# A change to a kernel

A Trainium2 kernel in raw Bass. Each change is traced through the code before it is run; then its result is given, and at the end why.

## The inputs

From the reference program:

~~~python
D_MODEL = 1024
BATCH = 1
SEQ = 256
DEPTH = 1
EPS = 1e-6
CONV_WIDTH = 4
N_BRANCHES = 3
GMLP_WIDTH = D_MODEL
GMLP_GROUPS = 8
GMLP_GROUP_DIM = GMLP_WIDTH // GMLP_GROUPS
GMLP_CHUNK = 128
LRU_WIDTH = D_MODEL
LRU_HEADS = 8
LRU_HEAD_DIM = LRU_WIDTH // LRU_HEADS
LRU_C = 8.0
SSD_WIDTH = D_MODEL
SSD_HEAD_DIM = 64
SSD_HEADS = SSD_WIDTH // SSD_HEAD_DIM
SSD_GROUPS = 4
SSD_HEADS_PER_GROUP = SSD_HEADS // SSD_GROUPS
SSD_STATE = 128
SSD_CHUNK = 128
SSD_CONV_DIM = SSD_WIDTH + 2 * SSD_GROUPS * SSD_STATE
MLP_HIDDEN = 4 * D_MODEL
GMLP_IN = 2 * GMLP_WIDTH
LRU_IN = 2 * LRU_WIDTH
SSD_IN = SSD_WIDTH + SSD_CONV_DIM + SSD_HEADS
GATE_IN = N_BRANCHES * D_MODEL
D_IN = GMLP_IN + LRU_IN + SSD_IN + GATE_IN
SPLIT_POINTS = (GMLP_IN,
                GMLP_IN + LRU_IN,
                GMLP_IN + LRU_IN + SSD_WIDTH,
                GMLP_IN + LRU_IN + SSD_WIDTH + SSD_CONV_DIM,
                GMLP_IN + LRU_IN + SSD_IN)
HEAD_DIM = 64
ATT_HEADS = 8
D_FF = 2816
def setup_inputs(seed=0):
    out = dict(first_inputs(seed))
    for name, value in second_inputs(seed + 1).items():
        if name != "x":
            out[name + "_2"] = value
    return out
def setup_inputs(seed=0):
    import zlib
    import numpy as np
    out = dict(_drawn_inputs(seed))
    spreads = {}
    factors = {'lru_b_r': 8.0,
     'lru_b_i': 6.653,
     'rwkv_w2_2': 2.798,
     'rwkv_k_k_2': 2.768,
     'rwkv_lnx_w_2': 3.679,
     'rwkv_lnx_b_2': 22.2,
     'ffn2_post_g_2': 3.543,
     'attn_out_g_2': 2.824,
     'rwkv_r_k_2': 2.892}
    for name, (base, spread) in spreads.items():
        noise = np.random.default_rng([zlib.crc32(name.encode()), seed]).standard_normal(out[name].shape)
        drawn = base * np.exp(spread * noise) if base else spread * noise
        out[name] = __import__('jax').numpy.asarray(drawn.astype(out[name].dtype))
    for name, factor in factors.items():
        out[name] = (out[name] * factor).astype(out[name].dtype)
    return out
~~~

## The kernel

This version passes the check below. Parts that the changes do not touch are left out, as marked.

~~~python
from contextlib import ExitStack
import numpy as np
import concourse.bass as bass
from concourse import mybir
F32 = mybir.dt.float32
F32R = mybir.dt.float32r
BF16 = mybir.dt.bfloat16
ALU = mybir.AluOpType
ACT = mybir.ActivationFunctionType
AX_X = mybir.AxisListType.X
P = 128
T = 256
# ... lines 13 to 27 left out
RC = 64
NRC = T // RC
# ... lines 30 to 55 left out
class Operand:
    def __init__(self, base, n, parts):
        self.base, self.n, self.free = base, n, 0
        self.hi, self.lo = parts
# ... lines 60 to 63 left out
        self.segs, self.mixed, self.tiles, self.rings, self.before = {}, {}, [], [], []
        self.last, self.turn = {}, 0
# ... lines 66 to 69 left out
        self.last[ring] = len(self.rings)
# ... lines 71 to 78 left out
        self.last, self.turn = {}, 1
# ... lines 80 to 108 left out
def plan():
# ... lines 110 to 133 left out
    p.seg("out_2", "w_out_2", 0, 8, "y_mix", by_token=True)
    ffn("ffn2")
    return p
OPERANDS = [("hn", 8, "A"), ("y_c", 8, "B0"), ("y_a", 8, "B1"), ("y_b", 8, "B0"), ("merged", 8, "A"),
            ("hn_mlp", 8, "B0"), ("mlp_hid", HIDDEN, "B1"), ("hn_ffn1", 8, "B0"), ("ffn1_hid", FF2, "B1"),
            ("hn_mix", 8, "A"), ("y_mix", 8, "A"), ("hn_ffn2", 8, "B0"), ("ffn2_hid", FF2, "B1")]
# ... lines 140 to 161 left out
    def do(self, ins):
        ins.then_inc(self.sem, 1)
        self.n += 1
    def settle(self, back=0):
        self.eng.wait_ge(self.sem, self.n - back)
SMALL_EVENTS = (
    "x_in x_half first_hi half_lo consts_in late_in lru_w_in step_v step_a sq rms_mm rms_sqrt hi_ready lo_ready tiles_used evacuated "
    "act_out op_ready set_up taps ssd_silu conv_done dt_mm dt_scaled sp_z sp_act dt_made rows_mm rows_made "
    "xs_tr xs_ev b_tr b_ev cb_mm cbm xdec st_mm st_ev rb_mm e_exp ex_exp mt ce y_mm y_ev "
    "yz gn_sq gn_mm gn_sqrt gn_inv gn_wide gn_done "
    "v_mm v_gelu v_mean v_sq v_var v_sqrt v_norm rs_turned gws mix_mm "
    "lru_conv ri_mm ri_sig gated_in lru_at lru_q lru_sqrt "
    "hid_t hid_hi acc_done tok_ev tok_sq tok_sd turned op_hi inv_h inv_wide mean_h h_root gains_in x_gained "
# ... lines 175 to 181 stand in the diff
def allocate(nc, ctx):
    k = Kit()
    k.nc = nc
    def sb(name, shape, dtype=F32):
        return ctx.enter_context(nc.sbuf_tensor(name, shape, dtype))
    raw_at = -(-nc.sbuf_base // 32) * 32
    k.raw = sb("raw_ring", [P, WRING, TILE])
    k.wlo = nc.alloc_sbuf_tensor_at("weight_lo", [P, WRING, TILE], F32R, offset=raw_at)
# ... lines 190 to 217 left out
    k.bank = [ctx.enter_context(nc.psum_tensor(f"bank{i}", [P, 512], F32)) for i in range(4)]
# ... lines 219 to 231 left out
    k.before = k.plan.before
    k.made, n = {}, 0
    for name, blocks, buf in OPERANDS:
        k.made[name] = Operand(n, blocks, k.operand[buf])
# ... lines 236 to 243 left out
    for name, _, buf in OPERANDS:
        k.made[name].free = last_use.get(buf, 0)
# ... lines 246 to 250 left out
    def region(start, blocks, width=T):
        return k.arena[:, start:start + blocks * width].rearrange("p (b t) -> p b t", b=blocks)
# ... lines 253 to 290 left out
    k.gain_rows = [k.arena[:, at_ + n * D:at_ + (n + 1) * D] for at_ in (16432, 12336) for n in range(2)]
    k.hid = region(10288, 8)
    k.sg = k.t
    k.junk = region(14384, 4, 512)
    k.stack = sb("stacked_identity", [P, RC])
    k.us = region(0, 15)
    k.upad = region(3840, 15, T + 2)
    k.qk = region(7712, 8)
# ... lines 299 to 305 stand in the diff
    k.reset = k.arena[:, 10784:11808]
    k.turned = region(10784, 4)
    k.bv = region(1024, 4)
    k.by_sine = [region(tail + 10240, 4), k.bv]
    k.swapped = [region(6144, 4), k.turned]
    k.ia = region(11808, 8)
    k.lc = region(13856, 8)
    k.lx = region(15904, 8)
    k.en = region(17952, 8)
    k.kd = region(20000, 8)
    k.cb, k.aq = (k.arena[:, tail + at_:tail + at_ + 4096].rearrange("p (d c b w t) -> p d c b w t", d=2, c=NRC, b=AB, w=2)
                  for at_ in (4096, 8192))
    k.att_v = region(tail, NCH, 512)
    k.att_s = region(tail + 1024, 2, 512)
    k.att_p = region(tail + 2048, 2, 512)
    k.att_o = region(tail + 3072, NCH, 512)
    k.att_mask = region(22048, 2)
    units = lambda start: region(start, 8, RC)
    k.vtok = [k.arena[:, at_:at_ + 512].rearrange("p (b h v) -> p b h v", b=AB, h=2)
              for at_ in (4096, tail + 4096, 4608, tail + 4608)]
# ... lines 326 to 334 left out
    k.xs, k.sa, k.st = units(0), units(512), units(2048)
    k.ysq = k.arena[:, 2560:3072].rearrange("p (c b v) -> p c b v", b=AB, c=2)
    k.ytok = k.pre[:].rearrange("p c (b v) -> p c b v", b=AB)
    k.lora = k.arena[:, tail + 10240:tail + 11776].rearrange("p (w n) -> p w n", w=3)
# ... lines 339 to 387 left out
def in_halves(k, t):
    first = k.segs["out_2"].start + WRING
# ... lines 390 to 392 left out
def sync_program(k, sp, a, out):
# ... lines 394 to 397 left out
    for t, (dram, index, w) in enumerate(k.plan.tiles):
# ... lines 399 to 414 left out
        if in_halves(k, t):
            sp.dma_start(k.raw[0:HD, slot, 0:w], a[dram][index, 0:HD, 0:w]).then_inc(k.landed[slot], 16)
            sp.wait_ge(k.s["sa_mm"], NRC // 2 + 1 + t - k.segs["out_2"].start - WRING)
# ... lines 418 to 420 left out
    for i, (m, half) in enumerate(BY_TOKENS):
        cols = slice(512 * half, 512 * half + 512)
# ... lines 423 to 425 left out
def gpsimd_program(k, pool):
    def low_parts(first, last):
        for t in range(first, last):
            slot, w = t % WRING, k.widths[t]
            pool.wait_ge(k.s["hi_ready"], t + 1)
            for part in (slice(0, w // 2), slice(w // 2, w)):
                last = k.nc.gpsimd.tensor_tensor(k.wlo[:, slot, part], k.raw[:, slot, part],
                                                 k.whi[:, slot, part].bitcast(F32), ALU.subtract)
            last.then_inc(k.s["lo_ready"], 1)
# ... lines 435 to 448 stand in the diff
            pool.wait_ge(k.s["u_mm"], 10 * (j // 2 - 1) + 9 + j % 2)
        for d in (1, 0):
            rows = slice(HD * d, HD * d + HD)
            pool.wait_ge(k.s["z_ev"], 4 * j + 4 - 2 * d)
            k.nc.gpsimd.tensor_tensor(k.nt[j % 2][rows], k.z4[j][rows, d, :, :, 0, :].rearrange("p h b t -> p (h b) t"),
                                      k.stack[rows].unsqueeze(1).to_broadcast([HD, 8, RC]), ALU.add).then_inc(k.s["nt_in"], 1)
            pool.wait_ge(k.s["nt_in"], 2 * j + 2 - d)
# ... lines 456 to 462 stand in the diff
    low_parts(before_rwkv, ahead)
    pool.wait_ge(k.s["lo_ready"], ahead)
    first_inverse(2)
    first_inverse(3)
    low_parts(ahead, k.total)
def block_product(k, ps, slot, op, b, blocks):
    n = slice(b * P, (b + 1) * P)
# ... lines 470 to 488 left out
        last = block_product(k, k.product[n][:, 0:T], t % WRING, op, b, kt)
    last.then_inc(k.s["tiles_used"], 1)
def high_products(k, slot, op, ps, b):
    weights, mm = slice(b * P, (b + 1) * P), k.nc.tensor.matmul
# ... lines 493 to 510 left out
        last = low_product(k, 0, op, ps, b)
# ... lines 512 to 518 left out
        last = low_product(k, t, op, ps, b)
    last.then_inc(k.s["tiles_used"], 1)
def dense(k, pe, name, after=None, ahead=None):
    seg = k.segs[name]
    op = k.made[seg.operand]
# ... lines 524 to 531 left out
BY_TOKENS = ((0, 0), (0, 1), (1, 0), (1, 1))
BY_FEATURES = ((0, 0), (1, 0), (0, 1), (1, 1))
def token_half(x, m, inner_first=False):
    if not inner_first:
        return x[:, m * P:(m + 1) * P]
    return x[:, RC:3 * RC] if m == 0 else x.rearrange("p (c t) -> p c t", c=NRC)[:, 0:4:3, :]
def token_product(k, pe, t, op, j, n, order, ready=None):
    mm, slot, b = k.nc.tensor.matmul, t % WRING, j % KB
    pe.wait_ge(k.s["lo_ready"], t + 1)
    if ready is None:
        pe.wait_ge(k.s["op_ready"], op.base + j + 1)
    else:
        pe.wait_ge(k.s["y_inner"], ready)
    for m, half in order:
        tok = slice(m * P, (m + 1) * P)
        hi, lo = op.hi[:, b, tok], op.lo[:, b, tok]
        ps, cols = k.bank[2 * m + half][:], slice(512 * half, 512 * half + 512)
        mm(ps, hi, k.whi[:, slot, cols], start=j == 0, stop=False)
        mm(ps, lo, k.whi[:, slot, cols], start=False, stop=False)
        last = mm(ps, hi, k.wlo[:, slot, cols], start=False, stop=j == n - 1)
        if j == n - 1 and (m, half) != (1, 1):
            last.then_inc(k.s["acc_done"], 1)
    if order[-1] == (1, 1):
        last.then_inc(k.s["tiles_used"], 1)
# ... lines 556 to 570 left out
        last = turned(1, b, k.x_tok, k.ident, start=b % 4 < 2)
# ... lines 572 to 579 left out
        last = turned(1, b, k.f_tok, k.diag, stop=b % 4 >= 2, copied=False)
        if b % 4 >= 2:
            last.then_inc(k.s["turned"], 1)
def column_sums(k, src, blocks, bank, weights=None):
    for b in range(blocks):
        last = k.nc.tensor.matmul(bank, (weights or k.ones)[:], src[:, b, :], start=b == 0, stop=b == blocks - 1)
    return last
def tensor_program(k, pe):
# ... lines 588 to 592 left out
    first_tile(k, pe, k.made["hn"], k.product[xbc.slot][:, 0:T])
    for i in range(1, RING):
        highs_first(k, pe, i, k.made["hn"], k.product[xbc.slot + i][:, 0:T])
# ... lines 596 to 599 left out
    for i in range(RING, xbc.n):
        tile_product(k, pe, xbc.start + i, xbc.slot + i, k.made["hn"], KB)
# ... lines 602 to 604 left out
    op, ps = k.made["hn"], k.bank[1][0:16, 0:T]
# ... lines 606 to 608 left out
        last = mm(ps, k.wdt_lo[:, b, :], op.hi[:, b, :], start=False, stop=b == KB - 1)
# ... lines 610 to 618 left out
    def values(b, order):
        seg, op = k.segs["v"], k.made["hn"]
        slot = (seg.start + b) % WRING
        pe.wait_ge(s["lo_ready"], seg.start + b + 1)
        for m, half in order:
# ... lines 624 to 626 left out
            tok, cols, ps = slice(m * P, (m + 1) * P), slice(512 * half, 512 * half + 512), k.product[n][:]
# ... lines 628 to 634 left out
    for b in range(KB - 2):
        values(b, BY_TOKENS)
        dt_by_token(b)
    for two in (BY_TOKENS[0:2], BY_TOKENS[2:4]):
        for b in (KB - 2, KB - 1):
            values(b, two)
# ... lines 641 to 648 left out
    def cb(ch):
# ... lines 650 to 653 left out
        for g in range(GROUPS):
            tok = slice(ch * P, (ch + 1) * P)
# ... lines 656 to 664 left out
    def ssd_inputs(i):
# ... lines 666 to 672 left out
        elif i == 2:
# ... lines 674 to 676 left out
        elif i == 4:
            x_by_token(2)
            x_by_token(3)
        elif i == 5:
# ... lines 681 to 684 left out
        elif i == 6:
            cb(0)
            cb(1)
            rb(0)
    def rb(n):
        if n == 0:
            pe.wait_ge(s["rows_made"], 1)
        elif n == 1:
# ... lines 693 to 709 left out
    def head_pair(n):
# ... lines 711 to 717 left out
        elif n >= 2:
# ... lines 719 to 748 left out
    def mix(n):
        if n >= 2:
            pe.wait_ge(s["op_ready"], k.made["y_a"].base + 2 * n - 2)
# ... lines 752 to 764 left out
    def behind_branch_c(i):
# ... lines 766 to 770 left out
        elif i in (3, 5):
# ... lines 772 to 785 left out
    def last_rows(t, op, n, order):
        for banks in (order[0:2], order[2:3], order[3:4]):
            for i in range(2):
                token_product(k, pe, t + i, op, n - 2 + i, n, banks)
    def token_major(name, order):
        seg = k.segs[name]
        for b in range(seg.n - 2):
            token_product(k, pe, seg.start + b, k.made[seg.operand], b, seg.n, order)
        last_rows(seg.start + seg.n - 2, k.made[seg.operand], seg.n, order)
# ... lines 795 to 802 left out
    def mixed(name, order, scale_behind=None):
        m = k.mixed[name]
        op, hid = k.made[m.operand], k.made[m.hidden]
# ... lines 806 to 808 left out
        for kind, j in m.order[LEAD:]:
            t, slot = m.tile[kind, j], m.slot[kind, j]
            if kind == "down":
                if j == 0:
                    pe.wait_ge(s["evacuated"], m.slot[first] + LEAD)
                if j < n - 2:
                    token_product(k, pe, t, hid, j, n, order)
                elif j == n - 1:
# ... lines 817 to 826 left out
    mixed("ffn1", BY_TOKENS, 4)
# ... lines 828 to 835 left out
    both_rows = (slice(0, HD), slice(HD, P))
    def by_head(out, lhs, rhs, start=True, stop=True):
        for rows in (slice(0, HD), slice(HD, P)):
# ... lines 839 to 854 left out
    def behind_qk(i):
# ... lines 856 to 866 left out
        if i == 2:
            pe.wait_ge(s["lora_in"], 2)
            lora(2, k.us[:, 14, :], 2, (slice(0, P),)).then_inc(s["lora_mm"], 1)
# ... lines 870 to 878 left out
        if i == 7:
            pe.wait_ge(s["g_ev"], 1)
            pe.wait_ge(s["bonus_in"], 1)
            for b in range(AB):
                last = mm(k.bank[2 + b // 2][:, (b % 2) * T:(b % 2 + 1) * T], k.blk[:], k.bonus[:, b, :],
                          start=True, stop=True)
            last.then_inc(s["bonus_mm"], 1)
    dense(k, pe, "qk", after=behind_qk)
    def values_by_token(i):
        seg, op = k.segs["att_v"], k.made["hn_mix"]
# ... lines 889 to 893 left out
        for m in range(NCH):
            for part in range(2):
                b, cols = 2 * i + part, slice(512 * part, 512 * part + 512)
# ... lines 897 to 907 left out
    def scores(n):
        if n:
            pe.wait_ge(s["s_red"], 2 * n)
            pe.wait_ge(s["bc_ev"], 3)
# ... lines 912 to 914 left out
        for it in range(NCH):
            for i, bank in enumerate(k.score_banks):
                rows = slice(HD * i, HD * i + HD)
# ... lines 918 to 953 left out
    def attention_by_feature():
        pe.wait_ge(s["o_fin"], 1)
        pe.wait_ge(s["bc_ev"], 6)
        for b in range(AB):
            chunks = k.turn_bank[b // 2][:, (b % 2) * T:(b % 2 + 1) * T].rearrange("p (c t) -> p c t", c=NRC)
            for ch in range(NCH):
                last = k.nc.tensor.transpose(chunks[:, 1::2, :] if ch else chunks[:, 2::-2, :],
                                             k.att_o[:, ch, b * P:(b + 1) * P], k.ident[:])
        last.then_inc(s["o_tr"], 1)
    half = lambda n: slice(HD * n, HD * n + HD)
    chunk = lambda d, j: NRC - 1 - j if d else j
# ... lines 965 to 972 left out
    def chunk_products(j, d, banks):
        c_ = chunk(d, j)
        for b in range(AB):
            for h in range(2):
                last = mm(banks[h][:, b * P:(b + 1) * P], k.cb[half(h), d, c_, b].rearrange("p w t -> p (w t)"),
                          k.aq[half(h), d, c_, b].rearrange("p w t -> p (w t)"), start=True, stop=True)
        last.then_inc(s["aq_mm"], 1)
    def keys_by_token(j, banks):
        for d in range(2):
            for b in range(AB):
                last = k.nc.tensor.transpose(banks[d][:, b * P:(b + 1) * P],
                                             k.cb[:, d, chunk(d, j), b].rearrange("p w t -> p (w t)"), k.ident[:])
        last.then_inc(s["bc_mm"], 1)
    def values_window(n):
        bank = k.slots[1]
        pe.wait_ge(s["bc_ev"], 4)
        if n:
            pe.wait_ge(s["v_tok_ev"], n)
        for b in range(AB):
            if n == 0:
                for i, c_ in enumerate((3, 0)):
                    last = mm(bank[half(i), b * P:(b + 1) * P], k.us[:, 8 + b, c_ * RC:(c_ + 1) * RC], k.ident[:],
                              start=True, stop=True)
            else:
                first = (0, 0, RC, 2 * RC)[n]
                last = k.nc.tensor.transpose(bank[:, b * P:(b + 1) * P], k.us[:, 8 + b, first:first + P], k.ident[:])
        last.then_inc(s["v_tok_mm"], 1)
# ... lines 1000 to 1003 left out
    def level_left(j, level):
        pe.wait_ge(s["t_ev"], nth(j, level, 5))
        if level == 1:
            pe.wait_ge(s["z_ev"], (8, 8, 12, 14)[j])
            pe.wait_ge(s["bc_ev"], 2)
        per_unit(LANES[j % 2][1], k.nt[j % 2], k.tc[j % 2]).then_inc(s["u_mm"], 1)
# ... lines 1010 to 1017 left out
    def block_end(last):
        blocks[0] += 1
        last.then_inc(s["half_mm"], 1)
        return blocks[0]
    def product(bank, out, u, lhs, rows, rhs, start=False, stop=False):
        return mm(column(bank, u)[half(out)], lhs, rhs, start=start, stop=stop, skip_group_check=True)
    y_block = [0]
    def from_state(j):
# ... lines 1026 to 1029 left out
        x, y, z, aq, st = k.chain_bank, k.y_bank, k.z4[j], k.aq, k.st
# ... lines 1031 to 1053 left out
        if j:
            pe.wait_ge(s["half_mm"], x_block)
# ... lines 1056 to 1060 left out
        pe.wait_ge(s["half_mm"], y_block[0])
# ... lines 1062 to 1076 left out
    def to_state(j):
        pe.wait_ge(s["sa_ev"], j + 1)
        state, y, z, sa = k.chain_bank, k.y_bank, k.z4[j], k.sa
        if j + 1 < NRC:
# ... lines 1081 to 1090 left out
        pe.wait_ge(s["half_mm"], y_block[0])
# ... lines 1092 to 1096 left out
        if j + 1 < NRC:
            pe.wait_ge(s["half_mm"], s_block)
# ... lines 1099 to 1107 left out
        pe.wait_ge(s["half_mm"], y_block[0])
# ... lines 1109 to 1115 left out
    pe.wait_ge(s["cbaq_made"], 3)
    pe.wait_ge(s["cb_made"], 1)
    chunk_products(0, 1, LANES[0])
    pe.wait_ge(s["cb_made"], 2)
# ... lines 1120 to 1122 left out
    attention(3)
    pe.wait_ge(s["z_ev"], 2)
    chunk_products(1, 0, LANES[0])
    pe.wait_ge(s["z_ev"], 4)
    keys_by_token(0, LANES[1])
    weighted_values(0)
    pe.wait_ge(s["z_ev"], 6)
    keys_by_token(1, SPARE_BANKS)
# ... lines 1131 to 1140 stand in the diff
        level_left(0, level)
        level_left(1, level)
        attention(4 + 2 * level)
        if level < 5:
            values_window(level - 1)
        level_both(0, level)
        attention(5 + 2 * level)
        if level == 5:
            pe.wait_ge(s["s_red"], ATT_HEADS)
            pe.wait_ge(s["v_tok_ev"], 4)
# ... lines 1151 to 1155 left out
    pe.wait_ge(s["tt_ev"], nth(1, 5, 5))
    chunk_products(3, 1, LANES[1])
    attention(17)
    pe.wait_ge(s["z_ev"], 10)
    chunk_products(3, 0, SPARE_BANKS)
    attention(18)
    level_left(2, 1)
    from_state(0)
# ... lines 1164 to 1177 stand in the diff
        token_product(k, pe, out_2.start + j, k.made["y_mix"], j, out_2.n, BY_TOKENS[2 + half:3 + half])
    def feature_major(n):
        pe.wait_ge(s["y_norm"], n + 1)
        for b in range(AB):
            for i, c_ in enumerate(((1, 2), (0, 3))[n]):
                last = by_head(k.slots[n][:, b * P + i * RC:b * P + (i + 1) * RC], k.ytok[:, c_, b, :], k.stack[:])
        last.then_inc(s["y_fm"], 1)
# ... lines 1185 to 1194 stand in the diff
        elif level == 4:
            solve(1)
            attention_by_feature()
        else:
            to_state(1)
        level_both(2, level)
        level_both(3, level)
    half_row(0)
    half_row(1)
    from_state(2)
    solve(2)
# ... lines 1206 to 1214 stand in the diff
        half_row(n)
    inner_tokens(4)
    inner_tokens(5)
    feature_major(1)
    inner_tokens(6)
    inner_tokens(7)
    for half in range(2):
        for j in range(AB, out_2.n):
            outer_tokens(j, half)
    turn_stream(k, pe, MIX_P, slots_before("ffn2"))
    mixed("ffn2", BY_TOKENS, 3)
def vector_evacuate(k, v, name, write, first=0, last=None):
    seg = k.segs[name]
    last = seg.n if last is None else last
# ... lines 1229 to 1240 left out
def make_operand(k, v, steps, name, first, src, scalar=None):
    op = k.made[name]
# ... lines 1243 to 1264 left out
def conv(k, v, steps, piece, bank, src, dst, w, n_blocks, done):
# ... lines 1266 to 1274 left out
    v.sem_inc(k.s[done[0]], 1)
# ... lines 1276 to 1286 left out
def merged_sum(k, v, steps, gate):
    op = k.made["merged"]
    v.wait_ge(k.s["tiles_used"], op.free)
    def write(i, t, j, q, product):
# ... lines 1291 to 1295 left out
        by_chunk = lambda x: x.rearrange("p (c t) -> p c t", c=NRC)
        from_, hi, lo = by_chunk(product), by_chunk(op.hi[:, i, :]), by_chunk(op.lo[:, i, :])
        pairs = ((slice(0, 2), slice(2, None, -2)), (slice(2, 4), slice(1, None, 2)))
# ... lines 1299 to 1305 left out
        v.sem_inc(k.s["evacuated"], 1)
        v.sem_inc(k.s["op_ready"], 1)
    return write
def vector_program(k, v):
    s, c, nv = k.s, Small(k), k.nc.vector
    st = Steps(v, s["step_v"])
# ... lines 1312 to 1315 left out
    v.sem_inc(s["set_up"], 1)
    nv.memset(k.xbc_pad[:, :, 0:3], 0.0)
    v.wait_ge(s["consts_in"], 16)
    op = k.made["hn"]
# ... lines 1320 to 1326 left out
    for half, (high, low) in enumerate((("first_hi", "half_lo"), ("hi_ready", "lo_ready"))):
        v.wait_ge(s[high], 1)
        part = slice(512 * half, 512 * half + 512)
# ... lines 1330 to 1339 left out
    v.sem_inc(s["set_up"], 1)
# ... lines 1341 to 1376 left out
    v.sem_inc(s["sp_z"], 1)
# ... lines 1378 to 1380 left out
    v.sem_inc(s["dt_made"], 1)
# ... lines 1382 to 1404 left out
    v.sem_inc(s["dt_made"], 1)
# ... lines 1406 to 1416 left out
    v.sem_inc(s["dt_made"], 1)
# ... lines 1418 to 1470 left out
    def group_norm(half):
# ... lines 1472 to 1477 left out
        v.sem_inc(s["gn_done"], 1)
# ... lines 1479 to 1509 left out
    def halves(name, first, bank):
        op = k.made[name]
        if op.free:
            v.wait_ge(s["tiles_used"], op.free)
        two = bank[:].rearrange("p (b t) -> p b t", b=2)
        hi, lo = (x[:, first:first + 2, :] for x in (op.hi, op.lo))
        st.do(nv.tensor_copy(hi, two))
        st.settle()
        nv.tensor_tensor(lo, two, hi.bitcast(F32), ALU.subtract).then_inc(s["op_ready"], 2)
    def mixed_values(n):
        v.wait_ge(s["mix_mm"], n + 1)
        two, bank = slice(2 * n, 2 * n + 2), k.bank[n % 2]
# ... lines 1522 to 1527 left out
        st.do(nv.tensor_tensor(g2, g2, k.u[:, two, :], ALU.mult))
# ... lines 1529 to 1546 left out
    def lru(half, step):
        blocks = [slice(4 * half + 2 * n, 4 * half + 2 * n + 2) for n in range(2)]
        banks = k.bank[2 * half:2 * half + 2]
        wide = lambda x: x.rearrange("p b t -> p (b t)")
        st.settle()
        if step == 0:
            v.wait_ge(s["lru_at"], 3 * half + 3)
            st.do(nv.memset(k.a[:, 4 * half:4 * half + 4, 0:1], 0.0))
            for two, bank in zip(blocks, banks):
                last = nv.scalar_tensor_tensor(bank[:], wide(k.r[:, two, :]), 1.0, bank[:], ALU.add, ALU.mult)
            last.then_inc(s["lru_q"], 1)
        elif step == 1:
            v.wait_ge(s["gated_in"], KB)
            v.wait_ge(s["lru_sqrt"], half + 1)
            for two, bank in zip(blocks, banks):
                st.do(nv.tensor_tensor(bank[:], bank[:], wide(k.i[:, two, :]), ALU.mult))
        elif step == 2:
            for two, bank in zip(blocks, banks):
                st.do(nv.tensor_tensor_scan(bank[:], wide(k.a[:, two, :]), bank[:], 0.0, ALU.mult, ALU.add))
        elif step == 3:
            for two, bank in zip(blocks, banks):
                st.do(nv.tensor_tensor(bank[:], bank[:], wide(k.gt[:, two, :]), ALU.mult))
# ... lines 1569 to 1593 left out
    def lows_of(name, src, gain, b):
        op = k.made[name]
        nv.scalar_tensor_tensor(op.lo[:, b, :], src, gain, op.hi[:, b, :].bitcast(F32), ALU.mult,
                                ALU.subtract).then_inc(s["op_ready"], 1)
    def lows_of_turned(name, gain):
        v.wait_ge(s["tiles_used"], k.made[name].free)
# ... lines 1600 to 1619 left out
    def low_of_hidden(m, j):
        op = k.made[m.hidden]
# ... lines 1622 to 1626 left out
    def mlp():
        m, act = k.mixed["mlp"], k.act_before["mlp"]
        v.wait_ge(s["tiles_used"], k.made[m.hidden].free)
# ... lines 1630 to 1646 left out
    for m, half in BY_TOKENS:
        cols = slice(512 * half, 512 * half + 512)
# ... lines 1649 to 1668 left out
    def scaled_stream(j):
        if j < 4:
            m, half = BY_TOKENS[j]
            cols = slice(512 * half, 512 * half + 512)
# ... lines 1673 to 1676 left out
    def added(m, half):
        cols = slice(512 * half, 512 * half + 512)
# ... lines 1679 to 1681 left out
    def renew(p, row):
# ... lines 1683 to 1689 left out
        for i, (m, half) in enumerate(BY_TOKENS):
            v.wait_ge(s["tok_sq"], sums[0] + i + 1)
            if i < 3 or p not in RENEWED:
                st.do(weighted(m, slice(512 * half, 512 * half + 512)))
# ... lines 1694 to 1697 left out
            else:
                st.do(weighted(1, slice(512, 768)))
                inverse(1)
                nv.tensor_scalar(k.diag[:], k.ident[:], c.inv[:, 1:2], None, ALU.mult).then_inc(s["tok_ev"], 1)
                weighted(1, slice(768, 1024)).then_inc(s["tok_ev"], 1)
# ... lines 1703 to 1713 left out
    def ffn(kind, late=None):
        m, act = k.mixed[kind], k.act_before[kind]
        v.wait_ge(s["tiles_used"], k.made[m.hidden].free)
# ... lines 1717 to 1766 left out
    wide = lambda x: x.rearrange("p b t -> p (b t)")
    def decay_scan(d):
        x, o = wide(k.lw[:, 4 * d:4 * d + 4, :]), wide(k.lc[:, 4 * d:4 * d + 4, :])
# ... lines 1770 to 1775 left out
    def decay_before():
        st.settle()
        nv.tensor_tensor(wide(k.lx), wide(k.lc), wide(k.lw), ALU.subtract).then_inc(s["l_ex"], 1)
# ... lines 1779 to 1787 left out
        nv.reciprocal(kk_inv, kk_root).then_inc(s["kk_norm"], 1)
    def kk_applied():
        v.wait_ge(s["kk_norm"], 7)
        for n in range(2):
            last = nv.tensor_tensor(k.bank[n][:], wide(k.kk[:, 2 * n:2 * n + 2, :]), k.bank[n][:], ALU.mult)
        last.then_inc(s["kk_norm"], 1)
    def directed_keys(d):
        v.wait_ge(s["kd_in"], d + 1)
# ... lines 1796 to 1810 stand in the diff
        st.settle()
        v.wait_ge(s["r_scaled"], 1)
        st.do(nv.tensor_tensor(k.bonus[:], k.bonus[:], k.turned, ALU.mult))
        st.settle()
        v.sem_inc(s["bonus_in"], 1)
    def bonus_values():
        v.wait_ge(s["bonus_mm"], 1)
        v.wait_ge(s["k_swap"], 64)
# ... lines 1819 to 1826 stand in the diff
        v.wait_ge(s["lora_mm"], 3)
        v.wait_ge(s["q_swap"], 64)
        for d in range(2):
            for n in range(2):
                two = slice(4 * d + 2 * n, 4 * d + 2 * n + 2)
                last = nv.tensor_tensor(of_block(k.aq, d, 0)[:, 2 * n:2 * n + 2],
                                        by_chunk(k.bank[n][:].rearrange("p (b t) -> p b t", b=2)),
                                        by_chunk(k.lx[:, two, :]), ALU.mult)
        last.then_inc(s["kk_norm"], 1)
    def decayed_queries():
        v.wait_ge(s["decay_exp"], 3)
        for d in range(2):
            st.do(nv.tensor_tensor(of_block(k.aq, d, 1), by_chunk(k.us[:, 0:4, :]),
                                   by_chunk(k.lc[:, 4 * d:4 * d + 4, :]), ALU.mult))
        v.wait_ge(s["wt_made"], 2)
        v.wait_ge(s["kk_norm"], 9)
        st.settle()
        v.sem_inc(s["cbaq_made"], 1)
# ... lines 1845 to 1852 stand in the diff
    bc = lambda x, n: x.unsqueeze(1).to_broadcast([P, n, x.shape[-1]])
    def rotated_in_part(i, t, j, q, product):
        what, b = i // 4, i % 4
        st.do(nv.tensor_tensor(k.qk[:, i, :], product, k.pre[:, 0, :], ALU.mult))
        nv.tensor_tensor(k.by_sine[what][:, b, :], product, k.pre[:, 1, :], ALU.mult).then_inc(s["evacuated"], 1)
    def rope(what, first, n):
        blocks = slice(first, first + n)
# ... lines 1860 to 1866 left out
    for i, b in enumerate(RWKV_ORDER):
# ... lines 1868 to 1875 left out
        elif i == 11:
            decay_scan(1)
        elif i == 13:
            decay_before()
    shifted_sum(14)
    v.wait_ge(s["lora_mm"], 2)
    for i in range(12):
        if i < 8:
            vector_evacuate(k, v, "qk", rotated_in_part, i, i + 1)
        if i == 1:
            norm_columns()
            kk_floor()
# ... lines 1888 to 1893 stand in the diff
            bonus()
        elif i == 5:
            kk_applied()
            kk_and_a()
        elif i == 7:
            decayed_keys()
            decayed_queries()
        elif i == 9:
# ... lines 1902 to 1907 left out
    def attention_scores(h):
# ... lines 1909 to 1911 left out
        for it in range(NCH):
            row = slice(it * T, it * T + T)
# ... lines 1914 to 1945 left out
    def attention_lows():
        op = k.made["y_mix"]
        for b in range(AB):
            v.wait_ge(s["y_att_ev"], 2 * (b // 2) + 2)
# ... lines 1950 to 1957 left out
    def chunk_products(j, d, banks):
        v.wait_ge(s["aq_mm"], 2 * j + 2 - d)
        for h in range(2):
            nv.tensor_tensor(k.z4[j][:, d, h].rearrange("p b w t -> p b (w t)"), banks[h][:].rearrange("p (b n) -> p b n", b=AB),
                             k.edges[:, d:d + 1, :].to_broadcast([P, AB, P]), ALU.mult).then_inc(s["z_ev"], 1)
# ... lines 1963 to 1967 left out
    def level_left(j, level):
        v.wait_ge(s["u_mm"], nth(j, level, 5))
        nv.tensor_tensor(k.uc[j % 2], units(LANES[j % 2][1]), k.levels[:, level:level + 1, :].to_broadcast([P, 8, RC]),
                         ALU.mult).then_inc(s["u_ev"], 1)
# ... lines 1972 to 1983 left out
    def outputs(j):
        v.wait_ge(s["yy_mm"], j + 1)
        y = by_way(units(k.y_bank))
        o = (k.ytok[:, 0:4:3], k.ytok[:, 1:3], k.ytok[:, 2:0:-1], k.ytok[:, 3::-3])[j]
        if j < NRC // 2:
            nv.tensor_copy(o, y).then_inc(s["y_taken"], 1)
        else:
            v.wait_ge(s["y_taken"], NRC // 2)
            nv.tensor_tensor(o, y, o, ALU.add).then_inc(s["y_taken"], 1)
    def y_norm(n, stage):
# ... lines 1994 to 2002 left out
        elif stage == 1:
# ... lines 2004 to 2006 left out
        elif stage == 2:
# ... lines 2008 to 2021 left out
            st.do(nv.tensor_scalar(k.gout[:, b, :], k.gout[:, b, :], col(k, "rwkv_lnx_w_2", b), None, ALU.mult))
        st.settle()
    def rwkv_outputs(n, b, between=None):
        op, two = k.made["y_mix"], slice(b, b + 2)
        mine = lambda x: (x[:, :, RC:3 * RC].rearrange("p b (c t) -> p b c t", c=2) if n == 0 else
                          x.rearrange("p b (c t) -> p b c t", c=NRC)[:, :, 0:4:3, :])
        if b == 0:
# ... lines 2029 to 2038 stand in the diff
        st.settle()
        last = nv.tensor_tensor(lo, y, hi.bitcast(F32), ALU.subtract)
        last.then_inc(s["op_ready"] if n else s["y_inner"], 2)
    attention(0)
    attention(2)
    v.wait_ge(s["masks_in"], 32)
    chunk_products(0, 1, LANES[0])
# ... lines 2046 to 2050 left out
    level_left(0, 1)
# ... lines 2052 to 2054 left out
    level_left(1, 1)
    turned(0, 1)
    turned(1, 1)
    for level in range(2, 6):
        level_left(0, level)
        level_left(1, level)
# ... lines 2061 to 2071 left out
    for level in range(1, 6):
        level_left(2, level)
        if level == 1:
            first_turned(3)
        level_left(3, level)
        if level == 2:
            new_state(0)
            outputs(0)
        elif level == 5:
            attention_lows()
            new_state(1)
            outputs(1)
# ... lines 2084 to 2087 left out
            attention_squares()
        elif level == 2:
            attention_sums()
        elif level == 3:
            attention_norm()
    gains()
    new_state(2)
    outputs(2)
# ... lines 2096 to 2103 stand in the diff
    rwkv_outputs(0, 2, lambda: y_norm(1, 3))
    rwkv_outputs(1, 0)
    rwkv_outputs(1, 2)
    v.wait_ge(s["gains_in"], 32)
    renew(MIX_P, k.gain_rows[2])
    lows_of_turned("hn_ffn2", lambda b: col(k, "ffn2_pre_g_2", b))
    renewed(MIX_P)
    stream_root()
# ... lines 2112 to 2122 left out
    last = seg.n if last is None else last
# ... lines 2124 to 2140 left out
def scalar_program(k, act, a):
    s, c, na = k.s, Small(k), k.nc.scalar
    st = Steps(act, s["step_a"])
# ... lines 2144 to 2147 left out
    op = k.made["hn"]
# ... lines 2149 to 2184 left out
    def silu(p):
        act.wait_ge(s["conv_done"], p + 1)
        two = slice(2 * p, 2 * p + 2)
        f(k.xc[:, two, :], k.xc[:, two, :], ACT.Silu).then_inc(s["ssd_silu"], 1)
# ... lines 2189 to 2202 left out
    def v_gelu(i):
        m, half = BY_TOKENS[i]
# ... lines 2205 to 2210 left out
    def v_square(i):
        m, half = BY_TOKENS[i]
# ... lines 2213 to 2248 left out
        bank = k.bank[n % 2]
# ... lines 2250 to 2309 left out
    def lru_decay(half):
        if half == 0:
            act.wait_ge(s["op_ready"], k.made["y_a"].base + KB)
        else:
            act.wait_ge(s["gated_in"], KB)
        h4 = slice(4 * half, 4 * half + 4)
# ... lines 2316 to 2325 left out
        for bank in k.bank[2 * half:2 * half + 2]:
# ... lines 2327 to 2358 left out
    def sums_norm(p, start, scale, bias):
        f(c.warm, k.eps[:, 0:1], ACT.Sqrt)
        for i, (m, half) in enumerate(BY_TOKENS):
# ... lines 2362 to 2367 left out
    def stream_norm(p):
        for i, (m, half) in enumerate(BY_TOKENS):
# ... lines 2370 to 2373 left out
    def highs_of_turned(p, name, gain, late):
        op = k.made[name]
# ... lines 2376 to 2385 left out
    def high_of_hidden(m, j):
        op = k.made[m.hidden]
# ... lines 2388 to 2395 left out
    act.wait_ge(s["tiles_used"], k.made[m.hidden].free)
# ... lines 2397 to 2427 left out
    for i, (m_, half) in enumerate(BY_TOKENS):
# ... lines 2429 to 2434 left out
    def ffn(kind):
        m = k.mixed[kind]
        act.wait_ge(s["tiles_used"], k.made[m.hidden].free)
        for kind_, j in m.order:
# ... lines 2439 to 2446 left out
            elif kind_ == "up" and j == FF2 - 1:
# ... lines 2448 to 2469 left out
    def sigmoids(dst, made, bias):
        act.wait_ge(s["lora_mm"], made)
# ... lines 2472 to 2476 left out
    for i in range(15):
# ... lines 2478 to 2482 left out
        elif i == 5:
            shifted(3)
            f(k.us[:, 14, :], k.us[:, 14, :], ACT.Sigmoid).then_inc(s["lora_in"], 1)
        elif i == 7:
            sigmoids(k.lw, 1, "rwkv_w0_2")
        elif i == 9:
# ... lines 2489 to 2492 left out
        elif i == 10:
            for b in range(AB):
                last = f(k.kk[:, b, :], k.us[:, 4 + b, :], ACT.Copy, scale=col(k, "rwkv_k_k_2", b))
        elif i == 11:
            sigmoids(k.ia, 2, "rwkv_a0_2")
        elif i == 13:
            act.wait_ge(s["lora_sig"], 16)
            for d in range(2):
                for b in range(AB):
                    last = f(k.kd[:, 4 * d + b, :], k.ia[:, 4 * d + b, :], ACT.Identity, bias=sm[:, 16 + b:17 + b],
                             scale=col(k, "rwkv_k_a_2", b))
                last.then_inc(s["kd_in"], 1)
    for i in range(12):
        if i < 8:
            scalar_segment(k, act, "qk", None, i, i + 1)
        elif i < 11:
            scalar_segment(k, act, "att_v", None, i - 8, i - 7)
        if i == 0:
            act.wait_ge(s["l_ex"], 1)
            f(k.en, k.lc, ACT.Exp, scale=rate).then_inc(s["decay_exp"], 1)
# ... lines 2513 to 2516 left out
        elif i == 1:
            f(k.lx, k.lx, ACT.Exp, scale=-rate).then_inc(s["decay_exp"], 1)
            act.wait_ge(s["kk_norm"], 3)
            f(sm[:, 224:240], sm[:, 208:224], ACT.Sqrt).then_inc(s["kk_norm"], 1)
        elif i == 2:
# ... lines 2522 to 2526 left out
        elif i == 3:
# ... lines 2528 to 2531 left out
        elif i == 4:
            act.wait_ge(s["decay_exp"], 1)
            f(k.lc, k.lc, ACT.Exp, scale=-rate).then_inc(s["decay_exp"], 1)
            act.wait_ge(s["decay_exp"], 3)
            for d, at_end in ((0, RC - 1), (1, 0)):
                ends = k.lc[:, 4 * d:4 * d + 4, :].rearrange("p b (c t) -> p b c t", c=NRC)[:, :, :, at_end]
# ... lines 2538 to 2559 left out
    def attention(p):
# ... lines 2561 to 2564 left out
        elif h < ATT_HEADS:
# ... lines 2566 to 2569 left out
    def attention_highs():
        op = k.made["y_mix"]
        act.wait_ge(s["o_tr"], 1)
        for b in range(AB):
            f(op.hi[:, b, :], k.turn_bank[b // 2][:, (b % 2) * T:(b % 2 + 1) * T], ACT.Copy,
              scale=col(k, "attn_out_g_2", b)).then_inc(s["y_att_ev"], 1)
# ... lines 2576 to 2586 left out
    def keys_by_token(j, banks):
        act.wait_ge(s["bc_mm"], j + 1)
        for d in range(2):
            f(k.tok[j][:, d].rearrange("p b h n -> p (b h n)"), banks[d][:], ACT.Copy).then_inc(s["bc_ev"], 1)
    def values_window(n):
        act.wait_ge(s["v_tok_mm"], n + 1)
        f(k.vtok[n].rearrange("p b h v -> p (b h v)"), k.slots[1][:], ACT.Copy).then_inc(s["v_tok_ev"], 1)
    def right_side(j):
        act.wait_ge(s["x_mm"], j + 1)
        f(k.xs, units(k.chain_bank), ACT.Copy).then_inc(s["x_ev"], 1)
    def solution(j):
        act.wait_ge(s["sa_mm"], j + 1)
        f(k.sa, units(k.chain_bank), ACT.Copy).then_inc(s["sa_ev"], 1)
    attention(0)
    attention(2)
    attention(3)
    keys_by_token(0, (k.bank[3], k.slots[0]))
# ... lines 2604 to 2612 stand in the diff
        attention(4 + 2 * level)
        if level < 5:
            values_window(level - 1)
        inverse(0, level)
        attention(5 + 2 * level)
        inverse(1, level)
    attention(17)
    right_side(0)
# ... lines 2621 to 2623 left out
    for level in range(1, 6):
        if level in ahead:
# ... lines 2626 to 2628 left out
        if level in behind:
            behind[level]()
    scalar_segment(k, act, "out_2", None, 0, 1)
    right_side(2)
    solution(2)
    scalar_segment(k, act, "out_2", None, 1, 2)
# ... lines 2635 to 2637 left out
    scalar_segment(k, act, "out_2", None, 2, 3)
# ... lines 2639 to 2641 left out
    scalar_segment(k, act, "out_2", None, 3, KB - AFTER)
    sums_norm(MIX_P, k.segs["out_2"].start + KB, 1.0, k.eps[:, 0:1])
    highs_of_turned(MIX_P, "hn_ffn2", lambda b: col(k, "ffn2_pre_g_2", b),
                    lambda: scalar_segment(k, act, "out_2", None, KB - AFTER, KB - AFTER + 1))
    scalar_segment(k, act, "out_2", None, KB - AFTER + 1, KB - AFTER + 2)
    stream_norm(MIX_P)
    scalar_segment(k, act, "out_2", None, KB - AFTER + 2, KB)
    ffn("ffn2")
    sums_norm(FFN2_P, end_of("ffn2"), 4.0, c.eps4)
def second_constants():
# ... lines 2652 to 2662 left out
        before = (s < r) if d == 0 else (s > r)
# ... lines 2664 to 2666 left out
    masks = np.concatenate(edges + [np.concatenate(two, axis=0) for two in zip(*levels)], axis=1).astype(np.float32)
# ... lines 2668 to 2759 left out
~~~

## The check

Each version is built for the chip and then run in the instruction-level simulator with its race detector on. The run must end, and the outputs must be finite and agree with the reference within bounds. A version can fail by a data race, a semaphore race, a deadlock, NaN or inf, wrong values, a read of memory that it has not written, or a refusal by the build. The simulator fills memory that was never written with NaN and refuses most reads of bytes that still belong to an earlier tile.

## Change 1, to the kernel above

~~~diff
--- before.py
+++ after.py
@@ -175,7 +175,7 @@
     "rope_in att_in masks_in padded us_in lora_in lora_mm lora_sig g_ev kk_norm kd_in "
     "l_ex decay_exp r_scaled wt_made bonus_in bonus_mm q_swap k_swap rope_ev "
     "vt_mm vt_ev s_mm s_red s_exp p_tr p_ev o_mm o_ev o_sq o_sqrt o_fin o_tr "
-    "v_tok_mm v_tok_ev kka cb_made cbaq_made y_att_ev aq_mm z_ev nt_in bc_mm bc_ev half_mm "
+    "v_tok_mm v_tok_ev cb_made cbaq_made y_att_ev aq_mm z_ev nt_in bc_mm bc_ev half_mm "
     "tt_first u_mm u_ev t_ev tt_mm tt_ev bonus_ev y_taken "
     "x_mm x_ev sa_mm sa_ev yy_mm ss_mm ss_ev y_sq y_sqrt y_norm y_fm y_inner"
 ).split()
@@ -299,7 +299,7 @@
     k.gout = region(3072, 4)
     tail = arena_floats
     k.lw = region(tail + 4096, 8)
-    k.bonus = region(tail + 6144, 4)
+    k.bonus = region(4096, 4)
     k.kk_sq = region(tail + 7168, 4)
     k.kk_wide = region(tail + 7168, 8, P)
     k.kk = region(tail + 9216, 4)
@@ -435,14 +435,6 @@
     before_rwkv = k.segs["out_2"].start
     pool.wait_ge(k.s["op_ready"], KB)
     low_parts(1, before_rwkv)
-    pool.wait_ge(k.s["kka"], 1)
-    pool.wait_ge(k.s["decay_exp"], 1)
-    pool.wait_ge(k.s["bonus_mm"], 1)
-    chunks = lambda x: x.rearrange("p b (c t) -> p b c t", c=NRC)
-    for d in (1, 0):
-        b_ = k.cb[:, d, :, :, d, :].rearrange("p c b t -> p b c t")
-        k.nc.gpsimd.tensor_tensor(b_, chunks(k.ia[:, 4 * d:4 * d + 4, :]), chunks(k.en[:, 4 * d:4 * d + 4, :]),
-                                  ALU.mult).then_inc(k.s["cb_made"], 1)
     pool.wait_ge(k.s["rope_ev"], 3)
     def first_inverse(j):
         if j >= 2:
@@ -456,7 +448,6 @@
         k.nc.gpsimd.tensor_tensor(k.ttc[j], k.nt[j % 2], k.levels[:, 0:1, :].to_broadcast([P, 8, RC]),
                                   ALU.mult).then_inc(k.s["tt_first"], 1)
         pool.wait_ge(k.s["tt_first"], j + 1)
-    pool.wait_ge(k.s["cb_made"], 2)
     first_inverse(0)
     first_inverse(1)
     ahead = before_rwkv + 5
@@ -1131,10 +1122,10 @@
     attention(5)
     level_left(0, 1)
     scores(1)
-    values_window(0)
     level_both(0, 1)
     attention(6)
     level_left(1, 1)
+    values_window(0)
     attention(7)
     level_both(1, 1)
     for level in range(2, 6):
@@ -1164,14 +1155,14 @@
     pe.wait_ge(s["z_ev"], 16)
     keys_by_token(2, SPARE_BANKS)
     out_2 = k.segs["out_2"]
-    def half_row(n):
+    def half_row(n, parts=slice(0, 2)):
         if n == 0:
             pe.wait_ge(s["tt_ev"], nth(2, 5, 5))
         elif n == 1:
             pe.wait_ge(s["tt_ev"], nth(3, 5, 5))
             pe.wait_ge(s["op_ready"], k.made["y_mix"].base + AB)
         j = n // 2
-        token_product(k, pe, out_2.start + j, k.made["y_mix"], j, out_2.n, BY_TOKENS[2 * (n % 2):2 * (n % 2) + 2])
+        token_product(k, pe, out_2.start + j, k.made["y_mix"], j, out_2.n, BY_TOKENS[2 * (n % 2):2 * (n % 2) + 2][parts])
     def inner_tokens(j):
         token_product(k, pe, out_2.start + j, k.made["y_mix"], j, out_2.n, BY_TOKENS[0:2], j - AB + 1 + (j - AB + 1) % 2)
     def outer_tokens(j, half):
@@ -1185,10 +1176,10 @@
     for level in range(1, 6):
         if level > 1:
             level_left(2, level)
-        level_left(3, level)
         if level == 1:
             solve(0)
-        elif level == 2:
+        level_left(3, level)
+        if level == 2:
             to_state(0)
         elif level == 3:
             from_state(1)
@@ -1206,9 +1197,10 @@
     half_row(2)
     to_state(2)
     half_row(3)
+    half_row(4, slice(0, 1))
     from_state(3)
     solve(3)
-    half_row(4)
+    half_row(4, slice(1, 2))
     feature_major(0)
     to_state(3)
     for n in range(5, 2 * AB):
@@ -1796,15 +1788,24 @@
         shifted(15)
         d4 = slice(4 * d, 4 * d + 4)
         st.do(nv.tensor_tensor(k.kd[:, d4, :], k.kd[:, d4, :], k.us[:, 4:8, :], ALU.mult))
+    by_chunk = lambda x: x.rearrange("p b (c t) -> p b c t", c=NRC)
+    of_block = lambda x, d, w: x[:, d, :, :, w, :].rearrange("p c b t -> p b c t")
+    def rates_and_growth():
+        v.wait_ge(s["decay_exp"], 1)
+        v.wait_ge(s["kd_in"], 2)
+        for d in (1, 0):
+            four = slice(4 * d, 4 * d + 4)
+            st.do(nv.scalar_tensor_tensor(wide(k.ia[:, four, :]), wide(k.ia[:, four, :]), -1.0, wide(k.en[:, four, :]),
+                                          ALU.mult, ALU.mult))
     def kk_and_a():
         st.settle()
         v.wait_ge(s["kk_norm"], 8)
-        for d in range(2):
+        for d in (1, 0):
             for n in range(2):
-                two = wide(k.ia[:, 4 * d + 2 * n:4 * d + 2 * n + 2, :])
-                st.do(nv.scalar_tensor_tensor(two, two, -1.0, k.bank[n][:], ALU.mult, ALU.mult))
-        st.settle()
-        v.sem_inc(s["kka"], 1)
+                last = nv.tensor_tensor(of_block(k.cb, d, d)[:, 2 * n:2 * n + 2],
+                                        by_chunk(k.ia[:, 4 * d + 2 * n:4 * d + 2 * n + 2, :]),
+                                        by_chunk(k.bank[n][:].rearrange("p (b t) -> p b t", b=2)), ALU.mult)
+            last.then_inc(s["cb_made"], 1)
     def bonus():
         st.settle()
         st.do(nv.tensor_tensor(k.bonus[:], k.kd[:, 0:4, :], k.kd[:, 4:8, :], ALU.add))
@@ -1819,8 +1820,6 @@
         for n in range(2):
             nv.tensor_tensor(k.bv[:, 2 * n:2 * n + 2, :], k.bank[2 + n][:].rearrange("p (b t) -> p b t", b=2),
                              k.us[:, 8 + 2 * n:10 + 2 * n, :], ALU.mult).then_inc(s["bonus_ev"], 1)
-    by_chunk = lambda x: x.rearrange("p b (c t) -> p b c t", c=NRC)
-    of_block = lambda x, d, w: x[:, d, :, :, w, :].rearrange("p c b t -> p b c t")
     wt = sm[:, 176:208].rearrange("p (u j) -> p u j", u=8)
     def decayed_keys():
         v.wait_ge(s["decay_exp"], 2)
@@ -1845,8 +1844,6 @@
     def grown_keys(d):
         st.settle()
         v.wait_ge(s["decay_exp"], 1)
-        if d:
-            v.wait_ge(s["bonus_mm"], 1)
         four = slice(4 * d, 4 * d + 4)
         nv.tensor_tensor(of_block(k.cb, d, 1 - d), by_chunk(k.kd[:, four, :]), by_chunk(k.en[:, four, :]),
                          ALU.mult).then_inc(s["cbaq_made"], 1)
@@ -1888,6 +1885,7 @@
             directed_keys(0)
         elif i == 2:
             grown_keys(0)
+            rates_and_growth()
             kk_inverse()
             directed_keys(1)
         elif i == 3:
@@ -2029,10 +2027,10 @@
             v.wait_ge(s["y_fm"], n + 1)
         y = k.slots[n][:, b * P:(b + 2) * P].rearrange("p (b c t) -> p b c t", b=2, c=2)
         st.do(nv.tensor_tensor(y, y, mine(k.gout[:, two, :]), ALU.mult))
+        if between:
+            between()
         st.settle()
         st.do(nv.tensor_tensor(y, y, mine(k.bv[:, two, :]), ALU.add))
-        if between:
-            between()
         st.settle()
         hi, lo = (x[:, 4 + b:6 + b, n * P:(n + 1) * P].rearrange("p b (c t) -> p b c t", c=2) for x in (op.hi, op.lo))
         st.do(nv.tensor_copy(hi, y))
@@ -2096,8 +2094,7 @@
     v.wait_ge(s["y_taken"], 3)
     for stage in range(4):
         y_norm(0, stage)
-    rwkv_outputs(0, 0)
-    outputs(3)
+    rwkv_outputs(0, 0, lambda: outputs(3))
     v.wait_ge(s["y_taken"], 4)
     for stage in range(3):
         y_norm(1, stage)
@@ -2604,9 +2601,9 @@
     keys_by_token(1, (k.bank[2], k.slots[1]))
     attention(5)
     attention(4)
-    values_window(0)
     attention(6)
     inverse(0, 1)
+    values_window(0)
     attention(7)
     inverse(1, 1)
     for level in range(2, 6):
~~~

### Trace

1. Hunks in order.
 - `SMALL_EVENTS` loses `kka`.
 - `k.bonus` moves from `region(tail + 6144, 4)` to `region(4096, 4)`, 1024 floats.
 - GpSimd loses the waits on `kka`, `decay_exp`, `bonus_mm`, its two `k.cb` products, and the wait `cb_made` 2.
 - TensorE's `values_window(0)` (bank `slots[1]`, `v_tok_mm`) moves behind `level_left(1, 1)`.
 - `half_row` gains `parts`.
 - `solve(0)` goes before `level_left(3, 1)`.
 - `half_row(4)` is split around `from_state(3)` and `solve(3)`.
 - VectorE gains `rates_and_growth`, and `kk_and_a` writes `k.cb` and increments `cb_made`. `by_chunk` and `of_block` move up.
 - `grown_keys` loses `bonus_mm` 1.
 - `rates_and_growth()` is called at i == 2.
 - `between` moves one operation earlier, and `outputs(3)` becomes such a `between`.
 - ScalarE's `values_window(0)` moves behind `inverse(0, 1)`.

2. Does the new `k.bonus` hit live data? It covers 4096..5119. `k.upad` is 3840 + 15*258 = 3840..7709, so blocks 0 to 4 overlap. `bonus()` runs at i == 3 of the second loop. `shifted_sum(14)` and then `directed_keys(0)` with `shifted(15)` come first, and `us` is finished by then. `swapped[0]` is 6144..7167 and `k.us` ends at 3840, both clear. `vtok[0]` (4096..4607) and `vtok[2]` (4608..5119) coincide. ScalarE writes `vtok[0]` only after `act.wait_ge(s["v_tok_mm"], n + 1)`. TensorE issues that matmul after the `bonus_mm` matmuls, and the Trainium skill (TensorE page) says matmuls complete in program order. So the readers of `bonus` are finished. The layouts at lines 326 to 334 are not printed.

3. What did the old place collide with? `k.cb` is tail+4096..8191, with d = 1 from tail+6144. The old bonus was inside the d = 1 half, which explains the removed `bonus_mm` waits. With the bonus gone, what else lies there? `kk_sq` and `kk_wide` are tail+7168..8191, inside d = 1. `kk_and_a` now writes this half at i == 5. Just before it, `kk_applied` waits `kk_norm` 7, and reads the widened inverses out of banks 0 and 1, so TensorE has finished reading `kk_wide`. `kk_and_a` then waits `kk_norm` 8. The half d = 0 overlaps `k.lw` (tail+4096..6143), whose last printed reader is `decay_before`, in the earlier loop and ahead of `grown_keys(0)`. Both halves are free.

4. `grown_keys(1)` has no printed call. The list at i == 3 begins with `bonus()`, and at i == 2 only `grown_keys(0)` appears, so the call lies in the omitted lines from i == 9. That is after `kk_applied`, and the overlap with `kk_wide` is closed as in step 3.

5. Is `k.ia` safe to change in place at i == 2? Its other reader is ScalarE's `f(k.kd[...], k.ia[...])`, which increments `kd_in` once per d; `v.wait_ge(s["kd_in"], 2)` covers both. `k.en` is written with `decay_exp` 1, also waited. ScalarE issues `kd_in` at its i == 13, before the `qk` loop, so no cycle arises. The products use `st.do`, and `kk_and_a` begins with `st.settle()`, so its reads of `ia` follow.

6. Values and shapes of `kk_and_a`. Old: ia * -1 * bank, then * en. New: ia * -1 * en, then * bank. The sign and factors are the same and rounding alone differs. The output `of_block(k.cb, d, d)[:, 2n:2n+2]` is [128, 2, 4, 64]; `ia` blocks 4d+2n by chunk are [128, 2, 4, 64]; a bank of 512 as b = 2, c = 4, t = 64 matches. The d = w = d choice is the old `[:, d, :, :, d, :]`. VectorE may read one PSUM tensor, and only one is given. Banks 0 and 1 remain for `decayed_keys`, whose `kk_norm` 9 comes later on the same engine.

7. Who counts `cb_made`? d = 1 gives 1 and d = 0 gives 2. TensorE waits 1 before `chunk_products(0, 1, ...)` and 2 afterwards; the old GpSimd order was also (1, 0). Only `last` carries the increment; its n = 0 neighbour is earlier on VectorE, a queue that the Trainium skill (PSUM page) calls strict FIFO, with the drain after each operation on the Vector page. The same page warns that the drain does not make a same-engine read-after-write safe; the consumer here is TensorE behind the later operation's completion, so that warning does not reach it.

8. GpSimd without its block: is `first_inverse(0)` still ordered? It waits `z_ev` 2 for d = 1 and 4 for d = 0. `z_ev` follows `aq_mm`, which follows TensorE's `cb_made` and `cbaq_made` waits. `low_parts` before it has its own `hi_ready` waits. The old reads of `ia` and `en` are VectorE's now and precede this chain.

9. `values_window(0)`. On TensorE the order is `level_both(0, 1)`, `attention(6)`, `level_left(1, 1)`, window, `attention(7)`. On ScalarE it is `attention(6)`, `inverse(0, 1)`, window, `attention(7)`. Could each wait for the other? ScalarE reaches the window needing level 1 of chain 0 and attention 6, both issued earlier by TensorE. TensorE reaches it needing `bc_ev` 4, from ScalarE's keys before `attention(5)`. `slots[1]` was emptied by that same `bc_ev` 4. `level_left(1, 1)` waits `t_ev` and `z_ev` 12; the producers of `t_ev` are not all printed, but nothing visible puts them behind ScalarE's `attention(7)`. The next window, n = 1, waits `v_tok_ev` 1.

10. `solve(0)` first: does it lose a needed wait? `from_state(0)` precedes it, ScalarE's `right_side(0)` needs only `x_mm` 1, and `tt_ev` nth(1, 5, 5) was waited earlier, so chain 0's inverse is complete. `level_left(3, 1)` uses LANES[1] and chain 3's data. The body of `solve` is not printed; no visible dependence on chain 3 exists.

11. `half_row(4, slice(0, 1))` gives j = 2 and order ((0, 0),), then slice(1, 2) gives ((0, 1),). Neither ends in (1, 1), so `tiles_used` is incremented only by `half_row(5)`, as before. Does `lo_ready` for out_2.start+2 come in time? GpSimd does `low_parts(before_rwkv, ahead)` with ahead = +5 before `first_inverse(2)`, and chain 2 is solved before this point. The default `parts` leaves the other rows at two banks; the accumulation `start=j == 0` is in rows 0 and 1 only.

12. `outputs(3)` inside `rwkv_outputs(0, 0)`: VectorE waits `yy_mm` 4 before it gives `y_inner` 2. TensorE issues `feature_major(0)`, then `to_state(3)`, then rows 5 to 7, and only then `inner_tokens(4)` waits `y_inner`. So `yy_mm` 4 does not need it. `outputs(3)` writes `ytok` chunks 3 and 0, while `feature_major(0)` reads 1 and 2. Its `y_taken` wait of 2 was met. After `between`, `st.settle()` still precedes the add on `y`. For `y_norm(1, 3)` the same settle follows the product, and it works on the other chunks.

13. Weighing. No printed line leads to a fault. The riskiest access is VectorE's write of `k.cb` d = 1 at i == 5 over `kk_wide`, closed by `v.wait_ge(s["kk_norm"], 7)`; next is `k.bonus` over `upad`, closed by `shifted(15)`. The remaining risk is in omitted buffer addresses and the `t_ev` chain. The forecast is that the version passes.

Verdict before the run: it passes the check (chance of passing: 80 in 100).

### Result

The version deadlocked.

~~~text
DeadlockException: Deadlock detected!
simulate(): machine quiescent with 64 timeline(s) still parked — deadlock:
  core 0 I-13224: parked on SemWait { wait: SyncWait { sync_type: semaphore, id: 244, ant_name: Some("sa_ev"), wait_mode: sem_ge_imm, wait_value: Some(2), wait_reg: None }, receive_overhead_ns: 29 }
  core 0 I-1634: parked on SemWait { wait: SyncWait { sync_type: semaphore, id: 118, ant_name: Some("hi_ready"), wait_mode: sem_ge_imm, wait_value: Some(275), wait_reg: None }, receive_overhead_ns: 35 }
[cut]
~~~

## Trying a fix

The first parked instruction waits for `sa_ev` at 2. The printed wait of that form is `pe.wait_ge(s["sa_ev"], j + 1)` in `to_state`, so j is 1. The change turned `elif level == 2:` into a fresh `if level == 2:` behind `level_left(3, level)`. The chain's closing `else: to_state(1)`, formerly reached at level 5 alone, now takes level 1 too. There only `solve(0)` has run. `sa_ev` 2 comes from ScalarE's `solution(1)` after `sa_mm` 2, from `solve(1)`, which TensorE issues at level 4, behind its own wait. The `hi_ready` 275 wait fits `low_parts` at t = 274 and is likely a consequence; the message is cut after it. Step 10 checked the moved `solve(0)` but missed the `else`. A repair must restrict that branch to level 5; this keeps `solve(0)` early.

~~~diff
--- before.py
+++ after.py
@@ -1187,5 +1187,5 @@
             solve(1)
             attention_by_feature()
-        else:
+        elif level == 5:
             to_state(1)
         level_both(2, level)
~~~

With `elif level == 5:` level 1 runs only `solve(0)`, and `to_state(1)` runs once, after `solve(1)` at level 4, so `sa_ev` 2 can arrive. No written count or buffer changes. What remains is code that the deadlock hid: the split `half_row(4)`, and `outputs(3)` and `y_norm(1, 3)` between the product and the add. Their printed waits close no cycle, and a settle still precedes the add. Left-out bodies keep some doubt; a pass is expected. Chance of passing: 88 in 100.

The patched version passed the check.

The run confirms that limiting the last arm to level 5 closes the deadlock, and nothing hidden behind it failed; the patched version was not run on a chip. This cures the fault, adds no order and keeps the rest of the change, the early `solve(0)` included. The moved buffer, the split `half_row(4)` and the shifted `between` passed only together, so no hunk is proven alone. The body of `solve` and ScalarE's call of `solution(1)` stand in left-out lines, so that `solve(1)` gives `sa_mm` 2 was read from the names and the printed waits.

## Why change 1 failed

The deciding rule: an engine passes its waits in program order, so a threshold that can be met only from behind the wait is never met, on every schedule. Before the change, `elif level == 2:` stood in one chain with `if level == 1:`, so level 1 could not reach `else:`. A chip would hang too (not run); the Trainium skill's page on debugging hangs lists unsatisfiable semaphore waits among the usual causes.

The trace in hindsight. Step 10 took the hunk as "`solve(0)` first" and asked which waits `solve(0)` and `level_left(3, 1)` need. It assumed that the rest of the chain still chose the same arm at each level. Writing out the first trip of the loop by hand, with every arm it enters, would have shown the extra call; no first trip was written down.

Step 1 already missed it by listing the move and not the new head of the chain. Step 9 gave the wrong `z_ev` threshold for `level_left(1, 1)`: `(8, 8, 12, 14)[j]` with j = 1 is 8, not 12, a slip that did not cause the deadlock. Step 12 placed `to_state(3)` correctly but relied on TensorE reaching it, which the failing version does not do. Step 13's "No printed line leads to a fault" is false, and it ranked buffer overlaps above control flow.

To carry over. When a change lifts an arm out of an `if`/`elif`/`else` chain, list which arm each case now takes, the `else` above all. Then check, for every wait in a newly reached arm, that the increments it counts can arrive without anything that the same engine issues behind that wait.
